# A change to a kernel

A Trainium2 kernel in raw Bass. Each change is traced through the code before it is run; then its result is given, and at the end why.

## The inputs

From the reference program:

~~~python
D_MODEL = 1024
BATCH = 1
SEQ = 512
DEPTH = 1
DEC_BATCH = 8
DEC_SEQ = 4
PAST_LEN = 4096
PAGE_SIZE = 128
MLSTM_WIDTH = D_MODEL // 2
MLSTM_HEADS = 4
MLSTM_DK = MLSTM_WIDTH // MLSTM_HEADS
MLSTM_DV = MLSTM_WIDTH // MLSTM_HEADS
CONV_WIDTH = D_MODEL - MLSTM_WIDTH
CONV_KERNEL = 31
CONV_GROUPS = 8
MIX_WIDTH = MLSTM_WIDTH + CONV_WIDTH
CHUNK = 64
IN_COLS = 4 * MLSTM_WIDTH + 2 * MLSTM_HEADS + 2 * CONV_WIDTH
PEER_HEADS = 8
N_KEYS = 128
N_EXPERTS = N_KEYS * N_KEYS
PEER_TOPK = 16
PEER_KEY_DIM = 256
PEER_HALF = PEER_KEY_DIM // 2
PEER_BLOCK = 256
EPS = 1e-6
kernel_name = 'hymba_mlstm_conformer_peer_step'
_drawn_inputs = setup_inputs
def setup_inputs(seed: int = 0) -> dict:
    key = jax.random.key(seed)
    ks = jax.random.split(key, 24)
    f32 = jnp.float32
    nrm = lambda k, s: jax.random.normal(k, s, dtype=f32)
    x_prompt = nrm(ks[0], (BATCH, SEQ, D_MODEL))
    x_sample = nrm(ks[1], (DEC_BATCH, DEC_SEQ, D_MODEL))
    state_C = 0.1 * nrm(ks[2], (DEPTH, DEC_BATCH, MLSTM_HEADS, MLSTM_DK, MLSTM_DV))
    state_n = 0.5 * nrm(ks[3], (DEPTH, DEC_BATCH, MLSTM_HEADS, MLSTM_DK))
    state_m = nrm(ks[4], (DEPTH, DEC_BATCH, MLSTM_HEADS))
    state_conv = 0.5 * nrm(ks[5], (DEPTH, DEC_BATCH, CONV_KERNEL - 1, CONV_WIDTH))
    norm_mix = 1.0 + 0.02 * nrm(ks[6], (DEPTH, D_MODEL))
    w_in = nrm(ks[7], (DEPTH, D_MODEL, IN_COLS)) * D_MODEL ** -0.5
    b_i = 0.1 * nrm(ks[8], (DEPTH, MLSTM_HEADS))
    b_f = 3.0 + 0.5 * nrm(ks[9], (DEPTH, MLSTM_HEADS))
    b_gates = jnp.concatenate([b_i, b_f], axis=-1)
    w_dw = nrm(ks[10], (DEPTH, CONV_KERNEL, CONV_WIDTH)) * CONV_KERNEL ** -0.5
    b_dw = 0.02 * nrm(ks[11], (DEPTH, CONV_WIDTH))
    gn_gain = 1.0 + 0.02 * nrm(ks[12], (DEPTH, CONV_WIDTH))
    gn_bias = 0.02 * nrm(ks[13], (DEPTH, CONV_WIDTH))
    w_out = nrm(ks[14], (DEPTH, MIX_WIDTH, D_MODEL)) * MIX_WIDTH ** -0.5
    norm_ffn = 1.0 + 0.02 * nrm(ks[15], (DEPTH, D_MODEL))
    w_query = nrm(ks[16], (DEPTH, D_MODEL, PEER_HEADS * PEER_KEY_DIM)) * D_MODEL ** -0.5
    keys1 = nrm(ks[17], (DEPTH, PEER_HEADS, N_KEYS, PEER_HALF)) * PEER_HALF ** -0.5
    keys2 = nrm(ks[18], (DEPTH, PEER_HEADS, N_KEYS, PEER_HALF)) * PEER_HALF ** -0.5
    u_experts = nrm(ks[19], (DEPTH, N_EXPERTS, D_MODEL)) * D_MODEL ** -0.5
    v_experts = 0.1 * nrm(ks[20], (DEPTH, N_EXPERTS, D_MODEL))
    norm_final = 1.0 + 0.02 * nrm(ks[21], (D_MODEL,))
    return {'x_prompt': x_prompt, 'x_sample': x_sample,
            'state_C': state_C, 'state_n': state_n, 'state_m': state_m, 'state_conv': state_conv,
            'norm_mix': norm_mix, 'w_in': w_in, 'b_gates': b_gates, 'w_dw': w_dw, 'b_dw': b_dw,
            'gn_gain': gn_gain, 'gn_bias': gn_bias, 'w_out': w_out, 'norm_ffn': norm_ffn,
            'w_query': w_query, 'keys1': keys1, 'keys2': keys2, 'u_experts': u_experts,
            'v_experts': v_experts, 'norm_final': norm_final}
def setup_inputs(seed=0):
    import zlib
    import numpy as np
    out = dict(_drawn_inputs(seed))
    spreads = {}
    factors = {'b_dw': 3.539, 'gn_gain': 5.921, 'gn_bias': 7.27, 'norm_ffn': 8.0, 'norm_final': 2.741}
    for name, (base, spread) in spreads.items():
        noise = np.random.default_rng([zlib.crc32(name.encode()), seed]).standard_normal(out[name].shape)
        drawn = base * np.exp(spread * noise) if base else spread * noise
        out[name] = __import__('jax').numpy.asarray(drawn.astype(out[name].dtype))
    for name, factor in factors.items():
        out[name] = (out[name] * factor).astype(out[name].dtype)
    return out
~~~

## The kernel

This version passes the check below. Parts that the changes do not touch are left out, as marked.

~~~python
import concourse.bass as bass
from concourse import mybir
from contextlib import ExitStack
D = 1024
KC = D // 128
SEQ, NB, NT = 512, 8, 4
NS = NB * NT
H = 4
CC = 4
TAPS = 31
HIST = TAPS - 1
QC = 16
PH = 8
TOPK = 16
PICKS = PH * TOPK
# ... lines 16 to 18 left out
PAIRS = [(0, 1, 16, 0), (1, 1, 8, 16), (2, 1, 5, 24), (3, 1, 4, 29), (4, 1, 3, 33), (5, 3, 2, 36), (8, 8, 1, 42)]
CAND = 50
HITS = 8
# ... lines 22 to 27 stand in the diff
N_W = N_IN + N_OUT + QC
W_SLOTS = 4
KINDS_IN = [("g", c) if h == 0 else ("a", c) for c in range(CC) for h in range(2)] + \
           [(kind, c) for kind in "kqvo" for c in range(H)]
PAUSE = 18
U_SLOTS, V_SLOTS = 8, 4
N_PICK = [PICKS * NS // 128] + [PICKS] * 4
FIRST_PICK = [sum(N_PICK[:t]) for t in range(5)]
# ... lines 36 to 41 stand in the diff
    jobs = []
    for g, tiles in enumerate(GROUPS):
        jobs += [("xT", t, half) for t in tiles for half in range(2)]
        jobs += [("gate_i", g), ("gate_f", g)]
        jobs += [("in", g, i) for i in range(N_IN)]
# ... lines 47 to 56 stand in the diff
        self.engine, self.sem, self.n = engine, sem, 0
    def __call__(self, ins):
        self.n += 1
# ... lines 60 to 63 left out
def build(nc, a, o):
# ... lines 65 to 67 left out
    J = pp_jobs()
    with ExitStack() as ctx:
# ... lines 70 to 73 left out
        def view(region_, at, **dims):
            n = 1
            for d in dims.values():
                n *= d
            flat = region_[:, at:at + n]
            if len(dims) == 1:
                return flat
            names = " ".join(dims)
            return flat.rearrange(f"p ({names}) -> p {names}", **dims)
        W = sb("w_ring", [128, W_SLOTS, KC, 128])
        x = sb("x_res", [128, 5, D])
        xn = sb("x_normed", [128, 4, D])
        xnT = sb("x_normed_T", [128, KC, GMAX])
# ... lines 87 to 89 left out
        up = sb("u_prompt", [128, CC, HIST + GMAX])
        mixT = sb("mix_T", [128, KC, GMAX])
        region = sb("region", [128, 3 * QC * 128])
        qT = view(region, 0, h=H, n=GMAX)
        kT = view(region, H * GMAX, h=H, n=GMAX)
# ... lines 95 to 101 stand in the diff
        V = [v_ring[:, s * D:(s + 1) * D] for s in range(V_SLOTS)]
        Cs = view(u_ring, 0, h=H, b=NB, e=128)
        us = view(v_ring, 0, c=CC, b=NB, w=HIST + NT)
        vm = [view(v_ring, 1088 + 1024 * i, b=NB, e=128) for i in range(2)]
        BT = view(v_ring, 3136, h=H, n=NS)
        Cp = sb("C_prompt", [128, H, 128])
        keys = sb("keys_T", [128, QC, 128])
# ... lines 109 to 164 left out
        cols = sb("cols", [128, 4, H])
# ... lines 166 to 175 left out
        yps = ctx.enter_context(nc.psum_tensor("y", [128, D], f32))
# ... lines 177 to 182 left out
        w_land = [sem(f"w_land{s}") for s in range(W_SLOTS)]
        consts = sem("consts")
        pp_full, pp_free = sem("pp_full"), [sem(f"pp_free{i}") for i in range(2)]
# ... lines 186 to 188 left out
        mix_c, conv_done, hist_ready = sem("mix_c"), sem("conv_done"), sem("hist_ready")
# ... lines 190 to 195 left out
        sumsq2, xn_ready = sem("sumsq2"), sem("xn_ready")
        spread_x = sem("spread_x")
        scores_read, picked = sem("scores_read"), sem("picked")
# ... lines 199 to 208 left out
        def filled(eng, job):
            eng.wait_ge(pp_full, J[job] + 1)
        def evacuated(eng, job):
            eng.wait_ge(pp_free[J[job] % 2], J[job] // 2 + 1)
        def bank(job):
# ... lines 214 to 224 stand in the diff
            def load_x(t):
                rows = TILES[t][0]
                src = a["x_sample"] if t == 0 else a["x_prompt"][(t - 1) * 128:t * 128, :]
# ... lines 228 to 235 stand in the diff
            sp.dma_start(wg[:, :, :], a["w_gates"]).then_inc(ld_small, 16)
            sp.dma_start(bi[:, :], a["b_gates"][0:H, :]).then_inc(ld_small, 16)
            sp.dma_start(bf[:, :], a["b_gates"][H:2 * H, :]).then_inc(ld_small, 16)
            for n in range(W_SLOTS):
                load_w(n)
            for dst, name in ((wdw[:, :, :], "w_dw"), (bdw[:, :], "b_dw"), (gng[:, :], "gn_gain"),
                              (gnb[:, :], "gn_bias"), (m0[:, :], "state_m"), (nsm[:, :, :], "state_n"),
                              (us[:, :, :, 0:HIST], "conv_hist")):
                sp.dma_start(dst, a[name]).then_inc(ld_small, 16)
            for t in (2, 3, 4):
                load_x(t)
# ... lines 247 to 253 stand in the diff
            sp.wait_ge(cs_added, H)
# ... lines 255 to 264 stand in the diff
            sp.wait_ge(att_done, 5)
            sp.dma_start(o["C_p"], Cp[:, :, :]).then_inc(out_p, 16)
            sp.dma_start(o["n_p"], npr[:, :]).then_inc(out_p, 16)
# ... lines 268 to 274 stand in the diff
                dst = o["y_s"] if t == 0 else o["y_p"][(t - 1) * 128:t * 128, :]
                sp.dma_start(dst, x[0:TILES[t][0], t, :]).then_inc(out_y, 16)
            sp.wait_ge(out_y, 16 * 5)
            sp.wait_ge(out_s, 16 * 4)
            sp.wait_ge(out_p, 16 * 4)
        @block.gpsimd
        def _(pool):
# ... lines 282 to 335 left out
            def gathers(*streams):
# ... lines 337 to 339 left out
                with pool.Fori(0, blocks // 2) as i:
                    for h in range(2):
                        for kind, t, lo, _ in streams:
                            src = idx[:, t % 3, :]
                            pool.tensor_copy(rings[kind][1][:, h, :],
                                             src[:, ds(i * 2 * BLOCK + (lo + h) * BLOCK, BLOCK)]).then_inc(staged, 1)
                        pool.wait_ge(staged, i * 2 * n + (base + (h + 1) * n))
                        for r in range(BLOCK):
                            for kind, t, lo, _ in streams:
                                table, now, ring, slots, land, freed = rings[kind]
                                s = r % slots
                                pool.wait_ge(freed, i * 2 * BLOCK + ((lo + h) * BLOCK + r + FIRST_PICK[t] + 1))
# ... lines 352 to 371 left out
            src = idx[:, 4 % 3, :]
            with pool.Fori(0, N_PICK[4] // 16) as i:
                n_pe, n_dve = 0, 0
                for r in range(16):
                    if r % BLOCK == 0:
                        pool.wait_ge(u_free, i * LAST_DVE + (u_first + U_SLOTS - LAST_DVE // 2 + n_dve))
                        pool.tensor_copy(last_idx[:, r:r + BLOCK], src[:, ds(i * 16 + r, BLOCK)]).then_inc(staged, 1)
                        pool.wait_ge(staged, i * 2 + (turns[0] + r // BLOCK + 1))
# ... lines 380 to 393 left out
        def _(pe):
            def job(name):
                n = J[name]
                if n >= 2:
                    pe.wait_ge(pp_free[n % 2], n // 2)
                return pp[n % 2]
            def transposes(name, src, rows, cols_of, count):
                p = job(name)
                for i in range(count):
                    ins = pe.transpose(p[:, i * 128:i * 128 + rows], cols_of(src, i), ident[0:rows, 0:rows])
                ins.then_inc(pp_full, 1)
# ... lines 405 to 425 stand in the diff
                    rows = TILES[t][0]
                    pe.wait_ge(xs_ready, t + 1)
                    for half in range(2):
                        transposes(("xT", t, half), x4n if t == 4 else xn[0:rows, XN_SLOT[t], :], rows,
                                   lambda s, i, half=half: s[:, (4 * half + i) * 128:(4 * half + i + 1) * 128], 4)
                for t in GROUPS[g]:
                    for half in range(2):
                        evacuated(pe, ("xT", t, half))
                if g == 0:
                    pe.wait_ge(ld_small, 16 * 11)
                for kind, at in (("gate_i", 0), ("gate_f", H)):
                    p = job((kind, g))
                    for k in range(KC):
                        ins = pe.matmul(p[0:H, 0:WIDTH[g]], wg[:, k, at:at + H], xnT[:, k, 0:WIDTH[g]],
                                        start=(k == 0), stop=(k == KC - 1))
                    ins.then_inc(pp_full, 1)
# ... lines 442 to 448 stand in the diff
                for c in range(CC):
                    p = job(("mean", g, c))
                    pe.matmul(p[:, 0:n], halves[:, :], cv[:, c, 0:n], start=True, stop=True).then_inc(pp_full, 1)
                for c in range(CC):
                    pe.wait_ge(squared, CC * g + c + 1)
                    p = job(("var", g, c))
                    pe.matmul(p[:, 0:n], halves[:, :], ct[:, c, 0:n], start=True, stop=True).then_inc(pp_full, 1)
            def attention(t):
                rows, col, g = TILES[t]
                nb = NB if t == 0 else 1
                slot = t - GROUPS[g][0]
                span = slice(col, col + rows)
# ... lines 461 to 497 left out
                ins.then_inc(pp_full, 1)
# ... lines 499 to 508 left out
                if t:
                    for h in range(H):
                        pe.matmul(pC[:, h * 128:(h + 1) * 128], kw[:, h, :], v[:, slot, h, :], start=True, stop=True)
                    for h in range(H):
                        ins = pe.matmul(pS[:, DN + h:DN + h + 1], kw[:, h, :], ones[:, :], start=True, stop=True)
# ... lines 514 to 525 stand in the diff
                    pe.wait_ge(cs_added, h)
                for half in range(2):
                    pe.matmul(yps[:, half * 512:(half + 1) * 512], kwS[:, h, :],
                              vm[h % 2][0:NS, 4 * half:4 * half + 4, :].rearrange("p b e -> p (b e)"),
# ... lines 530 to 559 stand in the diff
                if t:
                    pe.wait_ge(y_ready, t)
                for half in range(2):
                    pe.matmul(yps[0:rows, half * 512:(half + 1) * 512], ident[0:rows, 0:rows],
                              x[0:rows, t, half * 512:(half + 1) * 512], start=True, stop=True, skip_group_check=True)
                first = FIRST_PICK[t]
                turn = LAST_PE if t == 4 else BLOCK
                with pe.Fori(0, pe_picks(t) // turn) as i:
                    for r in range(turn):
                        s = r % V_SLOTS
                        pe.wait_ge(v_land[s], i * (16 * turn // V_SLOTS) + 16 * (first // V_SLOTS + r // V_SLOTS + 1))
                        pe.wait_ge(diag_ready, i * turn + (first + r + 1))
                        for half in range(2):
                            ins = pe.matmul(yps[0:rows, half * 512:(half + 1) * 512], diag[:, s, 0:rows],
                                            V[s][:, half * 512:(half + 1) * 512], start=False, stop=True,
                                            skip_group_check=True)
                        ins.then_inc(v_done, 1)
            pe.wait_ge(consts, N_CONST)
            inputs(0)
            project_inputs(0, range(PAUSE, N_IN))
            evacuated(pe, ("in", 0, N_IN - 1))
            evacuated(pe, ("in", 0, N_IN - 2))
# ... lines 582 to 599 stand in the diff
        def _(act):
            step = Steps(act, s_act)
            A = act.activation
            def norm1(g):
# ... lines 604 to 610 left out
                A(ss[:, 0, lo:hi], ss[:, 0, lo:hi], ACT.Sqrt, bias=eps[:, :], scale=1.0 / D).then_inc(sumsq1, 1)
            def scale_x(g):
                act.wait_ge(rstd1, g + 1)
                for t in GROUPS[g]:
                    rows = TILES[t][0]
                    dst = x4n if t == 4 else xn[0:rows, XN_SLOT[t], :]
                    if t == 4:
                        act.wait_ge(vm_ready, H)
                    A(dst, x[0:rows, t, :], ACT.Copy, scale=rstd[0:rows, 0, t:t + 1]).then_inc(xs_ready, 1)
            def spread_T(name, t, half, gain):
                rows, col, _ = TILES[t]
                job = (name, t, half)
                filled(act, job)
                if gain:
                    for i in range(4):
                        k = 4 * half + i
                        ins = A(xnT[:, k, col:col + rows], bank(job)[:, i * 128:i * 128 + rows], ACT.Copy, scale=gmix[:, k:k + 1])
                else:
                    ins = A(xnT[:, 4 * half:4 * half + 4, col:col + rows],
                            bank(job)[:, :].rearrange("p (i n) -> p i n", i=4)[:, :, 0:rows], ACT.Copy)
# ... lines 631 to 637 stand in the diff
                    for half in range(2):
                        spread_T("xT", t, half, True)
                for at, (kind, bias) in enumerate((("gate_i", bi), ("gate_f", bf))):
# ... lines 641 to 649 stand in the diff
                n = WIDTH[g]
                act.wait_ge(neg_f, g + 1)
                step(A(lf[:, 0:n], lf[:, 0:n], ACT.Exp))
                step.done()
                A(lf[:, 0:n], lf[:, 0:n], ACT.Ln, bias=1.0).then_inc(log_f, 1)
            def input_chunks(g, chunks):
                n = WIDTH[g]
                for i in chunks:
                    kind, c = KINDS_IN[i]
                    if g == 1 and kind == "k" and c == 0:
                        act.wait_ge(scores_read, 2)
# ... lines 661 to 674 left out
                    else:
                        dst, f = (v, ACT.Copy) if kind == "v" else (sigo, ACT.Sigmoid)
# ... lines 677 to 681 left out
                    ins.then_inc(free(job), 1)
            def exp_rows(t):
# ... lines 684 to 687 left out
                A(decR[:, 0:nb], decR[:, 0:nb], ACT.Exp).then_inc(rows_exp, 1)
            def mixer(g):
                n = WIDTH[g]
                for c in range(CC):
                    act.wait_ge(centred, CC * g + c + 1)
                    A(ct[:, c, 0:n], cv[:, c, 0:n], ACT.Square).then_inc(squared, 1)
                for c in range(CC):
                    job = ("var", g, c)
                    filled(act, job)
                    A(ct[:, c, 0:n], bank(job)[:, 0:n], ACT.Sqrt, bias=eps[:, :]).then_inc(free(job), 1)
                for c in range(CC):
                    act.wait_ge(normed, CC * g + c + 1)
                    A(mixT[:, CC + c, 0:n], cv[:, c, 0:n], ACT.Silu, bias=gnb[:, c:c + 1], scale=gng[:, c:c + 1]).then_inc(mix_c, 1)
                for t in GROUPS[g]:
                    rows, col, _ = TILES[t]
                    if t == 0:
                        act.wait_ge(att_b, 1)
                        A(BT, pB[:, 0:H * NS].rearrange("p (h n) -> p h n", h=H), ACT.Copy).then_inc(bt_copied, 1)
                    act.wait_ge(att_e, t + 1)
                    for h in range(H):
                        ins = A(att[0:rows, h, 0:rows], att[0:rows, h, 0:rows], ACT.Exp, bias=cols[0:rows, 0, h:h + 1])
                    ins.then_inc(att_w, 1)
                    if t + 1 in GROUPS[g]:
                        exp_rows(t + 1)
                    job = ("hT", t)
# ... lines 713 to 742 stand in the diff
            def gates(t):
                n = N_PICK[t]
                s = sub[:, t % 2, 0:n]
                act.wait_ge(u_free, U_SLOTS + FIRST_PICK[t] + n)
                step(A(s, s, ACT.Exp))
                A(dots[:, t % 2, 0:n], dots[:, t % 2, 0:n], ACT.Gelu).then_inc(z_act, 1)
            def diagonals(t):
                src = fold if t == 0 else ident
# ... lines 751 to 754 left out
                with act.Fori(0, pe_picks(t) // turn) as i:
                    for r in range(turn):
                        pick = r + r // 3 if t == 4 else r
                        act.wait_ge(v_done, i * turn + (first + r + 1))
                        A(diag[:, r % V_SLOTS, 0:w], src[:, 0:w], ACT.Copy,
                          scale=z[:, t % 2, ds(i * (16 if t == 4 else BLOCK) + pick, 1)]).then_inc(diag_ready, 1)
            def final(t):
# ... lines 762 to 765 left out
                src = acc if t == 4 else yps
                step(A(x[0:rows, t, :], src[0:rows, :], ACT.Square, accum_out=ss[0:rows, 2, t:t + 1]))
                step.done()
# ... lines 769 to 789 stand in the diff
                if t < 4:
                    gates(t + 1)
                final(t)
        @block.vector
        def _(dve):
# ... lines 795 to 797 left out
            def conv(g, pair):
                if g == 0:
                    parts = [(us, slice(0, NS), True), (up, slice(NS, WIDTH[0]), False)]
                else:
                    parts = [(up, slice(0, GMAX), False)]
# ... lines 803 to 820 left out
            def root1(g):
                dve.wait_ge(sumsq1, g + 1)
                lo, hi = GROUPS[g][0], GROUPS[g][-1] + 1
                dve.reciprocal(rstd[:, 0, lo:hi], ss[:, 0, lo:hi]).then_inc(rstd1, 1)
            def mixer_first(g):
# ... lines 826 to 835 left out
                for pair in range(2):
                    two = slice(2 * pair, 2 * pair + 2)
                    last = 4 * pair + 3
# ... lines 839 to 865 left out
            def rows_of(t):
                rows, col, g = TILES[t]
                b, gg, M, gx = (R[:, i, 0:rows] for i in (0, 1, 2, 6))
                span = slice(col, col + rows)
# ... lines 870 to 876 left out
                if sample:
# ... lines 878 to 884 left out
                    last = bt(M)[:, :, NT - 1:NT]
# ... lines 886 to 904 left out
            def attention(t):
                rows, col, g = TILES[t]
# ... lines 907 to 944 left out
                dve.tensor_tensor(den[0:rows, :], den[0:rows, :], pS[0:rows, DA:DA + H], ALU.add).then_inc(den_read, 1)
# ... lines 946 to 972 left out
            def sample_states():
                def masked(h):
                    dve.tensor_tensor(vm[h % 2][0:NS], bc(v[0:NS, 0, h, :], 1, [NS, NB, 128]),
                                      bc(bmask[:, :], 2, [NS, NB, 128]), ALU.mult).then_inc(vm_ready, 1)
                masked(0)
                for h in range(H):
# ... lines 979 to 984 left out
                    step(dve.tensor_tensor(nsm[:, h, :], nsm[:, h, :], dh, ALU.mult))
                    step.done()
                    dve.wait_ge(cs_new, h + 1)
# ... lines 988 to 1004 stand in the diff
                step(dve.reciprocal(rstd[0:rows, 1, t:t + 1], ss[0:rows, 1, t:t + 1]))
                step.done()
                if t == 0:
                    dve.wait_ge(ld_gains, 16)
# ... lines 1009 to 1020 stand in the diff
                    for c in chunks:
                        step(dve.max(topv[:, c, k], s[:, c, :]))
# ... lines 1023 to 1030 left out
                if part == 3 or t == 0:
                    step.done()
                    dve.tensor_copy(topf[:, 0:chunks[-1] + 1], topu[:, 0:chunks[-1] + 1]).then_inc(scores_read, 1)
                    dve.wait_ge(scores_read, t + 1)
            def candidates(t):
# ... lines 1036 to 1040 left out
                for out, src in ((cand, vals), (ceid, first)):
                    for i, ni, nj, at in PAIRS:
                        shape = [128, nh, ni, nj]
                        dst = out[:, 0:nh, at:at + ni * nj]
# ... lines 1045 to 1071 left out
            def experts_of(t, part):
                half = N_PICK[t] // TOPK // 2
# ... lines 1074 to 1084 left out
            def routing(t):
                return ([lambda p=p: top_lists(t, p) for p in range(4 if t else 1)] + [lambda: candidates(t)] +
                        [lambda p=p: experts_of(t, p) for p in range(2)])
            def dot_products(t, lo, hi):
                first = FIRST_PICK[t]
                if t == 0:
                    dve.wait_ge(spread_x, 48)
                    dve.wait_ge(xn_ready, 1)
                with dve.Fori(lo, hi) as i:
                    for r in range(BLOCK):
                        dve.wait_ge(u_land[r], i * 16 + 16 * (first // BLOCK + 1))
                        dve.scalar_tensor_tensor(out=U[r], in0=U[r], scalar=1.0, in1=xn[:, XN_SLOT[t], :],
                                                 op0=ALU.mult, op1=ALU.mult,
                                                 accum_out=dots[:, t % 2, ds(i * BLOCK + r, 1)]).then_inc(u_free, 1)
            def half_block(t, block, half):
                first = FIRST_PICK[t] + block * BLOCK
                for r in range(4 * half, 4 * half + 4):
                    pick = block * BLOCK + r
                    dve.wait_ge(u_land[r], 16 * (first // BLOCK + 1))
                    dve.scalar_tensor_tensor(out=U[r], in0=U[r], scalar=1.0, in1=xn[:, XN_SLOT[t], :],
                                             op0=ALU.mult, op1=ALU.mult,
                                             accum_out=dots[:, t % 2, pick:pick + 1]).then_inc(u_free, 1)
            def gates(t):
                n = N_PICK[t]
                nh = n // TOPK
                s = sub[:, t % 2, 0:n].rearrange("p (h k) -> p h k", k=TOPK)
                zt = z[:, t % 2, 0:n]
                dve.wait_ge(z_act, t + 1)
                if t >= 2:
                    dve.wait_ge(diag_ready, FIRST_PICK[t - 1])
                step(dve.tensor_reduce(zsum[:, 0:nh], s, AX.X, ALU.add))
                step.done()
                step(dve.reciprocal(zsum[:, 0:nh], zsum[:, 0:nh]))
                step.done()
                step(dve.tensor_tensor(zt.rearrange("p (h k) -> p h k", k=TOPK), s, bc(zsum[:, 0:nh], 2, [128, nh, TOPK]), ALU.mult))
                step.done()
                dve.tensor_tensor(zt, zt, dots[:, t % 2, 0:n], ALU.mult).then_inc(z_ready, 1)
            def last_rows():
# ... lines 1123 to 1125 left out
                with dve.Fori(0, N_PICK[4] // 16) as i:
                    for r in range(LAST_DVE):
                        dve.wait_ge(u_land[r], i * 16 + 16 * (land + 1))
                        dve.wait_ge(share, i * LAST_DVE + (r + 1))
                        dve.scalar_tensor_tensor(out=acc, in0=U[r], scalar=z[:, 0, ds(i * 16 + 4 * r + 3, 1)],
                                                 in1=acc, op0=ALU.mult, op1=ALU.add).then_inc(share, 1)
# ... lines 1132 to 1134 left out
                dve.wait_ge(share, 1 + N_PICK[4] * LAST_DVE // 16)
                dve.tensor_tensor(acc, acc, yps[:, :], ALU.add).then_inc(last_sum, 1)
            def final(t):
# ... lines 1138 to 1143 left out
                src = acc if t == 4 else yps
                dve.scalar_tensor_tensor(out=x[0:rows, t, :], in0=src[0:rows, :], scalar=rstd[0:rows, 2, t:t + 1],
                                         in1=gain[0:rows, :], op0=ALU.mult, op1=ALU.mult).then_inc(y_ready, 1)
            dve.wait_ge(consts, N_CONST)
            dve.memset(credit[:, 0:1], 0.0).then_inc(u_free, U_SLOTS)
            dve.memset(credit[:, 1:2], 0.0).then_inc(v_done, V_SLOTS)
# ... lines 1150 to 1192 stand in the diff
            for t in range(2, 5):
                parts = routing(t + 1) if t < 4 else []
                at = 0
                for part, end in zip(parts, (2, 3, 5, 7, 8, 10, 11)):
# ... lines 1197 to 1204 left out
def kernel(x_prompt, x_sample, state_C, state_n, state_m, state_conv, norm_mix, w_in, b_gates, w_dw, b_dw,
# ... lines 1206 to 1214 left out
    part = {"q": wi[:, 0:w], "k": wi[:, w:2 * w], "v": wi[:, 2 * w:3 * w], "o": wi[:, 3 * w:4 * w],
            "a": wi[:, 4 * w + 2 * H:4 * w + 2 * H + w], "g": wi[:, 4 * w + 2 * H + w:]}
    part = {name: chunks(p) for name, p in part.items()}
    w_all = np.concatenate([np.stack([part[kind][c] for kind, c in KINDS_IN]), chunks(w_out[0]), chunks(w_query[0])])
    chan = lambda p: p.reshape(CC, 128).T
    ins = {
        "x_sample": x_sample.reshape(NS, D), "x_prompt": x_prompt[0],
        "w_all": w_all,
        "w_gates": wi[:, 4 * w:4 * w + 2 * H].reshape(KC, 128, 2 * H).transpose(1, 0, 2),
        "b_gates": b_gates[0].reshape(2 * H, 1),
        "gain_mix": norm_mix[0].reshape(KC, 128).T,
# ... lines 1226 to 1237 left out
    ins = {name: np.ascontiguousarray(p) for name, p in ins.items()}
# ... lines 1239 to 1254 left out
~~~

## The check

Each version is built for the chip and then run in the instruction-level simulator with its race detector on. The run must end, and the outputs must be finite and agree with the reference within bounds. A version can fail by a data race, a semaphore race, a deadlock, NaN or inf, wrong values, a read of memory that it has not written, or a refusal by the build. The simulator fills memory that was never written with NaN and refuses most reads of bytes that still belong to an earlier tile.

## Change 1, to the kernel above

~~~diff
--- before.py
+++ after.py
@@ -22,6 +22,9 @@
 TILES = [(NS, 0, 0), (128, NS, 0), (128, 0, 1), (128, 128, 1), (128, 256, 1)]
 GROUPS = [(0, 1), (2, 3, 4)]
 WIDTH = [NS + 128, 384]
+SETS = [(0,), (1,), (2, 3, 4)]
+SET_OF = [0, 1, 2, 2, 2]
+SET_COLS = [slice(0, NS), slice(NS, NS + 128), slice(0, 384)]
 GMAX = 384
 XN_SLOT = [0, 1, 2, 3, 0]
 N_IN, N_OUT = 24, 8
@@ -36,6 +39,13 @@
 BLOCK = 8
 LAST_PE, LAST_DVE = 12, 4
 LEAD = 4
+W_JOBS = []
+for _s, _tiles in enumerate(SETS):
+    if _s != 1:
+        W_JOBS += [(("in", _s // 2, i), i) for i in range(N_IN)]
+    W_JOBS += [(("out", _s, j), N_IN + j) for j in range(N_OUT)]
+    W_JOBS += [(("query", _s, c), N_IN + N_OUT + c) for c in range(QC)]
+W_TURN = {job: n for n, (job, _) in enumerate(W_JOBS)}
 def pe_picks(t):
     return N_PICK[t] * LAST_PE // 16 if t == 4 else N_PICK[t]
 def pp_jobs():
@@ -47,10 +57,11 @@
         jobs += [("mean", g, c) for c in range(CC)] + [("var", g, c) for c in range(CC)]
         for t in tiles:
             jobs += [("kTr", t), ("hT", t)]
-        jobs += [("out", g, j) for j in range(N_OUT)]
-        jobs += [("x2T", t, half) for t in tiles for half in range(2)]
-        for c in range(QC):
-            jobs += [("query", g, c), ("score", g, c)]
+        for s in (0, 1) if g == 0 else (2,):
+            jobs += [("out", s, j) for j in range(N_OUT)]
+            jobs += [("x2T", t, half) for t in SETS[s] for half in range(2)]
+            for c in range(QC):
+                jobs += [("query", s, c), ("score", s, c)]
     return {name: n for n, name in enumerate(jobs)}
 class Steps:
     def __init__(self, engine, sem):
@@ -95,7 +106,8 @@
         cv = view(region, 2 * H * GMAX, c=CC, n=GMAX)
         ct = view(region, 3 * H * GMAX, c=CC, n=GMAX)
         score = view(region, 0, t=3, c=QC, k=128)
-        qry = mixT[:, 0:2, :]
+        scoreS = view(region, 3 * H * GMAX, c=QC // 4, k=128)
+        qry = [mixT[:, 0:2, 2 * 128:2 * 128 + NS], mixT[:, 0:2, 0:128], mixT[:, 0:2, :]]
         u_ring = sb("u_ring", [128, U_SLOTS * D])
         v_ring = sb("v_ring", [128, V_SLOTS * D])
         U = [u_ring[:, s * D:(s + 1) * D] for s in range(U_SLOTS)]
@@ -214,11 +226,6 @@
             return pp[J[job] % 2]
         def free(job):
             return pp_free[J[job] % 2]
-        def weight_job(n):
-            g, i = divmod(n, N_W)
-            if i < N_IN:
-                return "in", g, i
-            return ("out", g, i - N_IN) if i < N_IN + N_OUT else ("query", g, i - N_IN - N_OUT)
         block = ctx.enter_context(nc.Block())
         @block.sync
         def _(sp):
@@ -228,8 +235,8 @@
                 sp.dma_start(x[0:rows, t, :], src).then_inc(ld_x[t], 16)
             def load_w(n):
                 if n >= W_SLOTS:
-                    sp.wait_ge(pp_full, J[weight_job(n - W_SLOTS)] + 1)
-                sp.dma_start(W[:, n % W_SLOTS, :, :], a["w_all"][n % N_W]).then_inc(w_land[n % W_SLOTS], 16)
+                    sp.wait_ge(pp_full, J[W_JOBS[n - W_SLOTS][0]] + 1)
+                sp.dma_start(W[:, n % W_SLOTS, :, :], a["w_all"][W_JOBS[n][1]]).then_inc(w_land[n % W_SLOTS], 16)
             load_x(0)
             load_x(1)
             sp.dma_start(gmix[:, :], a["gain_mix"]).then_inc(ld_small, 16)
@@ -247,7 +254,13 @@
             sp.dma_start(Cs, a["state_C"]).then_inc(ld_state, 16)
             sp.dma_start(keys[:, :, :], a["keys_T"]).then_inc(ld_keys, 16)
             sp.dma_start(gain[:, :], a["norm_ffn"].broadcast_to([128, D])).then_inc(ld_gains, 16)
-            for n in range(W_SLOTS, N_W):
+            spread, states, late = W_TURN["query", 0, 4], W_TURN["out", 1, 1], W_TURN["query", 2, 4]
+            for n in range(W_SLOTS, spread):
+                load_w(n)
+            sp.wait_ge(xn_ready, 1)
+            for s in range(1, 4):
+                sp.dma_start(xn[NS * s:NS * (s + 1), 0, :], xn[0:NS, 0, :]).then_inc(spread_x, 16)
+            for n in range(spread, states):
                 load_w(n)
             sp.wait_ge(u_ready, 2)
             sp.dma_start(o["conv_s"], us[:, :, :, NT:NT + HIST]).then_inc(out_s, 16)
@@ -255,10 +268,7 @@
             sp.dma_start(o["C_s"], Cs).then_inc(out_s, 16)
             sp.dma_start(o["n_s"], nsm[:, :, :]).then_inc(out_s, 16)
             sp.dma_start(o["m_s"], m0[:, :]).then_inc(out_s, 16)
-            sp.wait_ge(xn_ready, 1)
-            for s in range(1, 4):
-                sp.dma_start(xn[NS * s:NS * (s + 1), 0, :], xn[0:NS, 0, :]).then_inc(spread_x, 16)
-            for n in range(N_W, 2 * N_W - QC + W_SLOTS):
+            for n in range(states, late):
                 load_w(n)
             sp.wait_ge(u_ready, 4)
             sp.dma_start(o["conv_p"], up[:, :, GMAX:GMAX + HIST]).then_inc(out_p, 16)
@@ -268,7 +278,7 @@
             sp.dma_start(o["m_p"], mprev[:, :]).then_inc(out_p, 16)
             sp.wait_ge(xn_ready, 5)
             sp.dma_start(gain[:, :], a["norm_final"].broadcast_to([128, D])).then_inc(ld_gains, 16)
-            for n in range(2 * N_W - QC + W_SLOTS, 2 * N_W):
+            for n in range(late, len(W_JOBS)):
                 load_w(n)
             for t in range(5):
                 sp.wait_ge(y_ready, t + 1)
@@ -405,21 +415,19 @@
             def weights(n):
                 pe.wait_ge(w_land[n % W_SLOTS], 16 * (n // W_SLOTS + 1))
                 return W[:, n % W_SLOTS, :, :]
-            def project(name, g, n, actT, rows_out):
-                w = weights(n)
+            def project(name, tiles, cols, actT, rows_out):
+                w = weights(W_TURN[name])
                 p = job(name)
                 if rows_out:
-                    parts = [(i, TILES[t][0], TILES[t][1]) for i, t in enumerate(GROUPS[g])]
-                else:
-                    parts = [(0, 128, 0)]
-                for i, rows, col in parts:
-                    for k in range(KC):
-                        if rows_out:
+                    for i, t in enumerate(tiles):
+                        rows, col, _ = TILES[t]
+                        for k in range(KC):
                             ins = pe.matmul(p[0:rows, i * 128:(i + 1) * 128], actT[:, k, col:col + rows], w[:, k, :],
                                             start=(k == 0), stop=(k == KC - 1))
-                        else:
-                            ins = pe.matmul(p[:, 0:WIDTH[g]], w[:, k, :], actT[:, k, 0:WIDTH[g]],
-                                            start=(k == 0), stop=(k == KC - 1))
+                else:
+                    for k in range(KC):
+                        ins = pe.matmul(p[:, 0:cols.stop - cols.start], w[:, k, :], actT[:, k, cols],
+                                        start=(k == 0), stop=(k == KC - 1))
                 ins.then_inc(pp_full, 1)
             def inputs(g):
                 for t in GROUPS[g]:
@@ -442,7 +450,7 @@
                 project_inputs(g, range(PAUSE))
             def project_inputs(g, chunks):
                 for i in chunks:
-                    project(("in", g, i), g, g * N_W + i, xnT, KINDS_IN[i][0] in "ov")
+                    project(("in", g, i), GROUPS[g], slice(0, WIDTH[g]), xnT, KINDS_IN[i][0] in "ov")
             def conv_stats(g):
                 n = WIDTH[g]
                 pe.wait_ge(conv_done, g + 1)
@@ -514,12 +522,12 @@
                     ins.then_inc(att_c, 1)
                 pe.wait_ge(hs_ready, t + 1)
                 transposes(("hT", t), num, rows, lambda s, h, rows=rows: s[0:rows, h, :], H)
-            def outputs(g):
-                pe.wait_ge(mix_c, CC * (g + 1))
-                for t in GROUPS[g]:
+            def outputs(s):
+                pe.wait_ge(mix_c, CC * (s // 2 + 1))
+                for t in SETS[s]:
                     evacuated(pe, ("hT", t))
                 for j in range(N_OUT):
-                    project(("out", g, j), g, g * N_W + N_IN + j, mixT, True)
+                    project(("out", s, j), SETS[s], None, mixT, True)
             def sample_states(h):
                 pe.wait_ge(vm_ready, h + 1)
                 if h:
@@ -530,30 +538,29 @@
                               start=True, stop=True)
                 pe.matmul(pS[:, DN + h * NB:DN + (h + 1) * NB], kwS[:, h, :], bmask[:, :],
                           start=True, stop=True).then_inc(cs_new, 1)
-            def queries(g):
-                for t in GROUPS[g]:
+            def queries(s):
+                for t in SETS[s]:
                     rows = TILES[t][0]
                     pe.wait_ge(xn_ready, t + 1)
                     for half in range(2):
-                        transposes(("x2T", t, half), xn, rows,
-                                   lambda s, i, t=t, half=half, rows=rows:
-                                   s[0:rows, XN_SLOT[t], (4 * half + i) * 128:(4 * half + i + 1) * 128], 4)
-                for t in GROUPS[g]:
+                        transposes(("x2T", t, half), xn[0:rows, XN_SLOT[t], :], rows,
+                                   lambda s, i, half=half: s[:, (4 * half + i) * 128:(4 * half + i + 1) * 128], 4)
+                for t in SETS[s]:
                     for half in range(2):
                         evacuated(pe, ("x2T", t, half))
-                if g == 0:
+                if s == 0:
                     pe.wait_ge(ld_keys, 16)
                 for c in range(QC):
-                    project(("query", g, c), g, g * N_W + N_IN + N_OUT + c, xnT, False)
-                    p = job(("score", g, c))
-                    evacuated(pe, ("query", g, c))
-                    for i, t in enumerate(GROUPS[g]):
-                        rows, col, _ = TILES[t]
+                    project(("query", s, c), None, SET_COLS[s], xnT, False)
+                    p = job(("score", s, c))
+                    evacuated(pe, ("query", s, c))
+                    for i, t in enumerate(SETS[s]):
+                        rows = TILES[t][0]
                         low = c // 4 * NS if t == 0 else 0
-                        ins = pe.matmul(p[low:low + rows, i * 128:(i + 1) * 128], qry[:, c % 2, col:col + rows], keys[:, c, :],
-                                        start=True, stop=True)
+                        ins = pe.matmul(p[low:low + rows, i * 128:(i + 1) * 128], qry[s][:, c % 2, i * 128:i * 128 + rows],
+                                        keys[:, c, :], start=True, stop=True)
                     ins.then_inc(pp_full, 1)
-                    if g == 0 and 2 <= c < 2 + 2 * H and c % 2 == 0:
+                    if s == 0 and 2 <= c < 2 + 2 * H and c % 2 == 0:
                         sample_states(c // 2 - 1)
             def experts(t):
                 rows, _, g = TILES[t]
@@ -582,18 +589,19 @@
             conv_stats(0)
             attention(0)
             attention(1)
-            outputs(0)
-            queries(0)
+            for s in (0, 1):
+                outputs(s)
+                queries(s)
+            experts(0)
             inputs(1)
-            experts(0)
             project_inputs(1, range(PAUSE, N_IN))
             evacuated(pe, ("in", 1, N_IN - 1))
             evacuated(pe, ("in", 1, N_IN - 2))
             conv_stats(1)
             for t in GROUPS[1]:
                 attention(t)
-            outputs(1)
-            queries(1)
+            outputs(2)
+            queries(2)
             for t in range(1, 5):
                 experts(t)
         @block.scalar
@@ -631,7 +639,6 @@
                 ins.then_inc(free(job), 1)
             def inputs(g):
                 n = WIDTH[g]
-                scale_x(g)
                 if g == 0:
                     act.wait_ge(ld_small, 16 * 11)
                 for t in GROUPS[g]:
@@ -641,9 +648,9 @@
                     job = (kind, g)
                     filled(act, job)
                     A(rowsIF[:, at, 0:n], bank(job)[0:H, 0:n], ACT.Identity, bias=bias[:, :]).then_inc(free(job), 1)
-                if g == 0:
-                    log_rows(0)
+                log_rows(g)
                 if g == 1:
+                    act.wait_ge(scores_read, 1)
                     act.wait_ge(hist_ready, 1)
                 input_chunks(g, range(PAUSE))
             def log_rows(g):
@@ -713,30 +720,33 @@
                     filled(act, job)
                     A(mixT[:, 0:H, col:col + rows], bank(job)[:, :].rearrange("p (h n) -> p h n", h=H)[:, :, 0:rows],
                       ACT.Copy).then_inc(free(job), 1)
-                for t in GROUPS[g]:
+            def norm2(s):
+                for t in SETS[s]:
                     rows = TILES[t][0]
-                    evacuated(act, ("out", g, N_OUT - 1))
-                    evacuated(act, ("out", g, N_OUT - 2))
+                    evacuated(act, ("out", s, N_OUT - 1))
+                    evacuated(act, ("out", s, N_OUT - 2))
                     if t == 4:
                         act.wait_ge(u_free, U_SLOTS + N_PICK[0])
                     step(A(xn[0:rows, XN_SLOT[t], :], x[0:rows, t, :], ACT.Square, accum_out=ss[0:rows, 1, t:t + 1]))
                     step.done()
                     A(ss[0:rows, 1, t:t + 1], ss[0:rows, 1, t:t + 1], ACT.Sqrt, bias=eps[0:rows, :], scale=1.0 / D).then_inc(sumsq2, 1)
-            def queries(g):
-                n = WIDTH[g]
-                for t in GROUPS[g]:
+            def queries(s):
+                cols = SET_COLS[s]
+                n = cols.stop - cols.start
+                for t in SETS[s]:
                     for half in range(2):
                         spread_T("x2T", t, half, False)
                 for c in range(QC):
-                    job = ("query", g, c)
+                    job = ("query", s, c)
                     filled(act, job)
-                    A(qry[:, c % 2, 0:n], bank(job)[:, 0:n], ACT.Copy).then_inc(free(job), 1)
-                    job = ("score", g, c)
+                    A(qry[s][:, c % 2, 0:n], bank(job)[:, 0:n], ACT.Copy).then_inc(free(job), 1)
+                    job = ("score", s, c)
                     filled(act, job)
-                    if g == 0:
+                    if s == 0:
                         part = slice(c // 4 * NS, (c // 4 + 1) * NS)
-                        step(A(score[part, 0, c % 4, :], bank(job)[part, 0:128], ACT.Copy))
-                        ins = A(score[:, 1, c, :], bank(job)[:, 128:256], ACT.Copy)
+                        ins = A(scoreS[part, c % 4, :], bank(job)[part, 0:128], ACT.Copy)
+                    elif s == 1:
+                        ins = A(score[:, 0, c, :], bank(job)[:, 0:128], ACT.Copy)
                     else:
                         ins = A(score[:, 0:3, c, :], bank(job)[:, 0:384].rearrange("p (t k) -> p t k", t=3), ACT.Copy)
                     ins.then_inc(free(job), 1)
@@ -769,21 +779,26 @@
                 A(ss[0:rows, 2, t:t + 1], ss[0:rows, 2, t:t + 1], ACT.Sqrt, bias=eps[0:rows, :], scale=1.0 / D).then_inc(sumsq3, 1)
             act.wait_ge(consts, N_CONST)
             norm1(0)
+            scale_x(0)
             inputs(0)
             exp_rows(0)
             input_chunks(0, range(PAUSE, N_IN))
+            mixer(0)
+            norm2(0)
             norm1(1)
-            mixer(0)
             queries(0)
-            inputs(1)
+            norm2(1)
+            scale_x(1)
+            queries(1)
             gates(0)
-            log_rows(1)
             diagonals(0)
             final(0)
+            inputs(1)
             exp_rows(2)
             input_chunks(1, range(PAUSE, N_IN))
             mixer(1)
-            queries(1)
+            norm2(2)
+            queries(2)
             gates(1)
             for t in range(1, 5):
                 diagonals(t)
@@ -988,17 +1003,17 @@
                     step(dve.tensor_tensor(nsm[:, h, :], nsm[:, h, :], pS[:, DN + h * NB:DN + (h + 1) * NB], ALU.add))
                     dve.tensor_tensor(Cs[:, h, :, :].rearrange("p b e -> p (b e)"),
                                       Cs[:, h, :, :].rearrange("p b e -> p (b e)"), yps[:, :], ALU.add).then_inc(cs_added, 1)
-            def residual(g, j):
-                job = ("out", g, j)
+            def residual(s, j):
+                job = ("out", s, j)
                 filled(dve, job)
                 span = slice(j * 128, (j + 1) * 128)
-                if g == 0:
-                    step(dve.tensor_tensor(x[0:NS, 0, span], x[0:NS, 0, span], bank(job)[0:NS, 0:128], ALU.add))
-                    ins = dve.tensor_tensor(x[:, 1, span], x[:, 1, span], bank(job)[:, 128:256], ALU.add)
+                if s == 0:
+                    dst, src = x[0:NS, 0, span], bank(job)[0:NS, 0:128]
+                elif s == 1:
+                    dst, src = x[:, 1, span], bank(job)[:, 0:128]
                 else:
-                    ins = dve.tensor_tensor(x[:, 2:5, span], x[:, 2:5, span],
-                                            bank(job)[:, 0:384].rearrange("p (t e) -> p t e", t=3), ALU.add)
-                ins.then_inc(free(job), 1)
+                    dst, src = x[:, 2:5, span], bank(job)[:, 0:384].rearrange("p (t e) -> p t e", t=3)
+                dve.tensor_tensor(dst, dst, src, ALU.add).then_inc(free(job), 1)
             def norm2(t):
                 rows = TILES[t][0]
                 dve.wait_ge(sumsq2, t + 1)
@@ -1009,12 +1024,11 @@
                 dve.scalar_tensor_tensor(out=xn[0:rows, XN_SLOT[t], :], in0=x[0:rows, t, :], scalar=rstd[0:rows, 1, t:t + 1],
                                          in1=gain[0:rows, :], op0=ALU.mult, op1=ALU.mult).then_inc(xn_ready, 1)
             def top_lists(t, part):
-                g = TILES[t][2]
-                s = score[:, t - GROUPS[g][0]]
+                s = scoreS if t == 0 else score[:, 0 if t == 1 else t - 2]
                 chunks = range(4 * part, 4 * part + 4)
                 last = chunks[-1] if t else QC - 1
-                evacuated(dve, ("score", g, last))
-                evacuated(dve, ("score", g, last - 1))
+                evacuated(dve, ("score", SET_OF[t], last))
+                evacuated(dve, ("score", SET_OF[t], last - 1))
                 topu = topi.bitcast(u32)
                 for half in range(2):
                     k = slice(8 * half, 8 * half + 8)
@@ -1150,43 +1164,50 @@
             root1(0)
             dve.wait_ge(ld_small, 16 * 11)
             mixer_first(0)
-            root1(1)
             dve.tensor_copy(up[:, :, 0:HIST], up[:, :, 128:128 + HIST]).then_inc(hist_ready, 1)
             group_norm(0)
             for t in GROUPS[0]:
                 attention(t)
             for j in range(N_OUT):
                 residual(0, j)
-            for t in GROUPS[0]:
-                norm2(t)
+            norm2(0)
+            root1(1)
             sample_states()
-            for part in routing(0):
-                part()
+            parts = routing(0)
+            for j in range(N_OUT):
+                if j % 2 == 0:
+                    parts[j // 2]()
+                residual(1, j)
+            norm2(1)
             lists, rest = routing(1)[0:4], routing(1)[4:]
-            for part in lists:
-                part()
-            dot_products(0, 0, N_PICK[0] // BLOCK)
+            dot_products(0, 0, 2)
+            lists[0]()
+            dot_products(0, 2, 3)
+            lists[1]()
+            dot_products(0, 3, 4)
+            lists[2]()
+            lists[3]()
+            gates(0)
             for part in rest:
                 part()
-            gates(0)
+            dot_products(1, 0, 3)
             mixer_first(1)
-            dot_products(1, 0, 1)
             group_norm(1)
             for i, t in enumerate(GROUPS[1]):
                 attention(t)
-                dot_products(1, i + 1, i + 2)
+                dot_products(1, i + 3, i + 4)
             for j in range(N_OUT):
-                residual(1, j)
-                half_block(1, 4 + j // 2, j % 2)
+                residual(2, j)
+                half_block(1, 6 + j // 2, j % 2)
             for t in GROUPS[1]:
                 norm2(t)
             final(0)
             lists, rest = routing(2)[0:4], routing(2)[4:]
-            dot_products(1, 8, 11)
+            dot_products(1, 10, 13)
             lists[0]()
-            dot_products(1, 11, 14)
+            dot_products(1, 13, 15)
             lists[1]()
-            dot_products(1, 14, 16)
+            dot_products(1, 15, 16)
             gates(1)
             for part in lists[2:] + rest:
                 part()
~~~

### Trace

1. The hunks in order.
- `SETS`, `SET_OF`, `SET_COLS`: three work sets, with columns 0:32, 32:160 and 0:384.
- `W_JOBS`, `W_TURN`: the weight order for the ring `W`.
- `pp_jobs`: out, x2T, query and score now run per set on the two `pp` banks.
- `scoreS` at region 4608 (the `ct` bytes); `qry` becomes three views of `mixT`.
- SP: `load_w`, the split points, and the spread of `xn` moved earlier.
- PE: `project`, `outputs`, `queries` per set; `experts(0)` before `inputs(1)`.
- ACT: `norm2` and `scale_x` taken out as calls, a new wait on `scores_read`, `norm1(1)` later, `log_rows(1)` inside `inputs(1)`.
- DVE: `residual`, `top_lists`, and a new interleave of routing, residuals and dots.

2. Weight order. Set 0 gives 24+8+16 = 48 turns, set 1 gives 24 (48 to 71), set 2 gives 48 (72 to 119), with `_s // 2` = 1 for the second "in" set. `W_TURN["query",0,4]` = 36, `["out",1,1]` = 49, `["query",2,4]` = 108. The SP ranges 4..35, 36..48, 49..107, 108..119 leave no gap. PE calls in(0), out 0, query 0, out 1, query 1, in(1), out 2, query 2: the same order.

3. Can SP block its own producers? Load 35 waits for turn 31, ("out",0,7). Then `xn_ready` ≥ 1 comes from DVE `norm2(0)`, which needs only set 0's residuals. Load 48 waits for turn 44, ("query",0,12). Then `cs_added` ≥ 4 needs PE's state matmuls at c = 2, 4, 6, 8, whose weights are turns up to 40. Load 107 waits for ("out",2,7); `xn_ready` 5 needs no query. No cycle lies in SP.

4. Job order against banks. `J` runs out 0, x2T of tile 0, query/score 0, then the same for set 1. PE issues exactly that. ACT takes x2T, query and score, DVE takes out. `job` waits for the job two back, so increments of one `pp_free` by ACT and DVE are ordered through PE. The dropped `step` in `residual` leaves one tensor_tensor that itself increments, so `evacuated` on out 6 and 7 covers all eight writes of x.

5. Does `qry[0]` destroy `mixT` before set 1's output projection? It is `mixT[:, 0:2, 256:288]`; group 0 uses columns 0:160. Disjoint. `qry[1]` writes 0:128 only after `filled(("query",1,0))`, behind all of `outputs(1)` on PE, where MATMULs complete in program order by the Trainium skill's TensorE page. PE reads `qry[1]` from 0, and the bank was filled from `xnT[:, k, 32:160]` into 0:128, so the columns match.

6. `scoreS` occupies region 4608:5120, inside `ct`. Group 0's `ct` use ends before DVE signals `xn_ready`, which PE requires before x2T. Each c writes partitions `c // 4 * 32` and column block `c % 4`: c=0 gives 0:32 block 0, c=6 gives 32:64 block 2, c=15 gives 96:128 block 3. All 128 by 4 blocks are written. `top_lists(0)` reads chunks 0..3 after scores 14 and 15. Tile 1's scores land in region 0:2048, disjoint, over `qT`/`kT` that PE's attention has finished with. Later overwriting is held by `act.wait_ge(scores_read, 1)` for the first chunks and by the printed wait for 2 at "k".

7. DVE against PE around `sample_states`. ACT finishes `norm2(0)` and `norm1(1)` without PE queries, so DVE `root1(1)` passes. DVE then exchanges `vm_ready`, `cs_new` and `cs_added` with PE in `queries(0)`. After that, routing(0) has exactly four parts (1+1+2), used at j = 0, 2, 4, 6. `residual(1, j)` frees out jobs, and PE waits no more than that.

8. `experts(0)` now follows `queries(1)` at once. Its first matmul overwrites `yps` with no printed wait on `cs_added` 4. Is DVE's last read of `yps` ordered? ("out",1,2) waits for the freeing of ("out",1,0) by `residual(1,0)`, which follows `sample_states` in DVE's FIFO. Hence that read precedes the overwrite, and no bank collision arises.

9. Progress of experts. ACT finishes `queries(1)`, then `gates(0)` waits for `u_free` = 8+32. DVE does blocks 0-1, list, block 2, list, block 3: 32 dots, none needing ACT beyond scores already evacuated. DVE `gates(0)` follows, then `rest`, then tile 1's blocks 0 to 2. ACT's `final(0)` needs all of V for tile 0. The Pool stream calls are left out; DVE consumes three tile 1 blocks before needing group 1 inputs, where it formerly consumed one before `group_norm(1)`, so any interleave there has more room.

10. Counts for tile 1: blocks 0,1,2, then 3,4,5 beside attention, then halves of 6,7,8,9, then 10-12, 13-14, 15. Sixteen blocks, once each and in order; `FIRST_PICK[1]` = 32 gives u_land 16*(4+1) at block 0.

11. `log_rows(1)` before the chunks waits for `neg_f` 2. The producer in `mixer_first` is left out; group 0 already uses this order, with `log_rows(0)` before `input_chunks`. DVE arrives there after dots(1,0,3), which need no ACT input work.

12. `scale_x(1)` writes xn slots 2 and 3 and `x4n` early, before `experts(0)`. Its guards `rstd1` 2 and `vm_ready` H are both met. Slots 2 and 3 have no printed reader or writer until the transposes. The definition of `x4n` is left out; a wait on completed masks (reads of `v`) rather than on `cs_new` fits bytes outside the V ring, but this is not shown.

13. `norm1(1)` now runs after `norm2(0)`. Where does its squared output go? Those lines are left out. If it went to `xn[:, XN_SLOT[4]]`, slot 0, it would meet DVE's `norm2(0)` write and SP's spread into rows 32:128. The printed lines neither show nor exclude it. This remains the largest open point.

14. Set 2 keeps the old forms: `score[:, 0:3]`, lists at `t - 2`, `SET_OF` = 2, `mix_c` 8. `norm2` for t=4 still waits for `u_free` 40 before writing slot 0. The transposes slice `xn[0:rows, XN_SLOT[t], :]`, legal operands.

15. Weighing: no fault follows from the printed lines. The riskiest printed access is the early overwrite of `yps`, closed by `dve.tensor_tensor(dst, dst, src, ALU.add).then_inc(free(job), 1)` for ("out",1,0). The unseen scratch of `norm1` could yield a data race. The forecast is a pass, with moderate doubt from that scratch.

Verdict before the run: it passes the check (chance of passing: 62 in 100).

### Result

The version passed the check.

## Why change 1 passed

A near version deadlocked:

~~~text
DeadlockException: Deadlock detected!
simulate(): machine quiescent with 28 timeline(s) still parked — deadlock:
  core 0 I-124: parked on SemWait { wait: SyncWait { sync_type: semaphore, id: 114, ant_name: Some("pp_full"), wait_mode: sem_ge_imm, wait_value: Some(43), wait_reg: None }, receive_overhead_ns: 0 }
  core 0 I-2427: parked on SemWait { wait: SyncWait { sync_type: semaphore, id: 115, ant_name: Some("pp_free0"), wait_mode: sem_ge_imm, wait_value: Some(16), wait_reg: None }, receive_overhead_ns: 29 }
[cut]
~~~

From that version to this one:

~~~diff
--- before.py
+++ after.py
@@ -1165,5 +1165,4 @@
             dve.wait_ge(ld_small, 16 * 11)
             mixer_first(0)
-            root1(1)
             dve.tensor_copy(up[:, :, 0:HIST], up[:, :, 128:128 + HIST]).then_inc(hist_ready, 1)
             group_norm(0)
~~~

ACT's call `norm1(1)`, whose Sqrt carries the second `sumsq1` increment, now comes after `mixer(0)` and `norm2(0)`. Both need DVE: `act.wait_ge(centred, CC * g + c + 1)` needs `group_norm(0)`, and `evacuated(act, ("out", s, N_OUT - 1))` needs set 0's residuals. DVE's `root1(1)` opens with `dve.wait_ge(sumsq1, g + 1)`, that is 2. The version therefore deletes the call after `mixer_first(0)` and places it after DVE's `norm2(0)`.

The near version keeps the early call. DVE stops there while ACT, inside `mixer(0)`, cannot reach `norm1(1)`. The message fits by count. Group 0's jobs run xT 0 to 3, gates 4 and 5, in 6 to 29, mean 30 to 33, var 34 to 37, kTr/hT 38 to 41, and ("out",0,0) is 42.

`pp_free0` ≥ 16 is PE at job 32, ("mean",0,2), waiting for job 30 to be freed, likely by the blocked `group_norm(0)`. `pp_full` ≥ 43 waits for ("out",0,0), likely SP loading turn 28 (`W_JOBS[24]`).

The rule comes from the code's waits: the producer may not stand behind work that needs the waiter. In the passing kernel before the change, ACT called `norm1(1)` before `mixer(0)`, which made the early `root1(1)` safe.

On a chip. No chip run of this version is shown, and a pass in the simulator leaves that open.

The trace in hindsight. Step 7 decided it: "ACT finishes `norm2(0)` and `norm1(1)` without PE queries, so DVE `root1(1)` passes". It never set the deleted early call against `mixer(0)`, where the near version hangs, and step 1 did not list that deletion.

Step 3 is false in "which needs only set 0's residuals": DVE's `norm2(0)` also waits for `sumsq2` 1 from ACT and `ld_gains` 16.

Steps 9, 11, 12 and 13 rested in part on left-out lines (the Pool streams, `neg_f`, `x4n`, the `norm1` scratch); step 9's "any interleave there has more room" is a guess. The pass settles these doubts for the simulator: no race or hang was found. It does not show where the scratch lies.

To carry over. When a producer call such as `norm1(1)` is moved later on one in-order engine, find the waiter on the other engine and check that nothing now ahead of the producer needs work that stands behind that waiter.
